# A change to a kernel

A Trainium2 kernel in raw Bass. Each change is traced through the code before it is run; then its result is given, and at the end why.

## The inputs

From the reference program:

~~~python
D_MODEL = 1024
BATCH = 1
SEQ = 256
DEPTH = 2
GRID_W = 64
CTX_LEN = 256
N_MIXERS = 4
HEAD_DIM = 64
ATTN_SCALE = HEAD_DIM ** -0.5
ROPE_THETA = 10000.0
NORM_EPS = 1e-6
Q_BLOCK = 128
N_MOD = 6
DA_HEADS = D_MODEL // (2 * HEAD_DIM)
NA_HEADS = D_MODEL // HEAD_DIM
NA_ROWS_MAX = 8
NA_COLS = 16
LRU_WIDTH = D_MODEL
LRU_BLOCK = 256
LRU_BLOCKS = LRU_WIDTH // LRU_BLOCK
LRU_CONV = 4
LRU_C = 8.0
GQA_Q_HEADS = D_MODEL // HEAD_DIM
GQA_KV_HEADS = GQA_Q_HEADS // 4
D_FF = 4 * D_MODEL
N_FOX = 6
N_DSA = 5
N_SB = 5
N_IDX_HEADS = 8
IDX_DIM = 64
TOPK_MAX = 256
N_MEM = 256
N_CA_HEADS = 4
CA_HEAD_DIM = 128
D_FF_2 = 2816
N_BRANCH = 3
HALF_STEP = 0.5
FGATE_BIAS_OFFSET = 3.0
FOX_W = N_FOX * HEAD_DIM
DSA_W = N_DSA * HEAD_DIM
SB_W = N_SB * HEAD_DIM
CA_W = N_CA_HEADS * CA_HEAD_DIM
IN_SPLITS = (3 * FOX_W, N_FOX, 3 * DSA_W, N_IDX_HEADS * IDX_DIM, IDX_DIM, N_IDX_HEADS, 3 * SB_W, N_BRANCH * D_MODEL)
_drawn_inputs = setup_inputs
def setup_inputs(seed=0):
    out = dict(first_inputs(seed))
    for name, value in second_inputs(seed + 1).items():
        if name != "x":
            out[name + "_2"] = value
    return out
def setup_inputs(seed=0):
    import zlib
    import numpy as np
    out = dict(_drawn_inputs(seed))
    spreads = {}
    factors = {'norm1_g': 6.374,
     'norm2_g': 3.005,
     'a_q_norm_g': 8.0,
     'a_k_norm_g': 8.0,
     'a_lambda_q1': 4.54,
     'a_lambda_k1': 5.833,
     'a_lambda_q2': 4.504,
     'a_lambda_k2': 5.464,
     'a_subln_g': 5.749,
     'b_q_norm_g': 8.0,
     'b_k_norm_g': 8.0,
     'b_rpb': 8.0,
     'ffn1_norm_2': 4.157,
     'mix_norm_2': 2.883,
     'b_fgate_2': 49.704,
     'ca_norm_2': 8.0,
     'mem_norm_2': 8.0,
     'ffn2_norm_2': 5.457,
     'final_norm_2': 7.895}
    for name, (base, spread) in spreads.items():
        noise = np.random.default_rng([zlib.crc32(name.encode()), seed]).standard_normal(out[name].shape)
        drawn = base * np.exp(spread * noise) if base else spread * noise
        out[name] = jnp.asarray(drawn.astype(out[name].dtype))
    for name, factor in factors.items():
        out[name] = (out[name] * factor).astype(out[name].dtype)
    return out
~~~

## The kernel

This version passes the check below. Parts that the changes do not touch are left out, as marked.

~~~python
import math
from contextlib import ExitStack
import numpy as np
import concourse.bass as bass
from concourse import mybir
F32 = mybir.dt.float32
F32R = mybir.dt.float32r
I32 = mybir.dt.int32
ALU = mybir.AluOpType
ACT = mybir.ActivationFunctionType
P = 128
D = 1024
KT = D // P
S = 256
CTX = slice(0, S)
LAT = slice(S, 2 * S)
ALL = slice(0, 2 * S)
DEPTH = 2
HEAD = 64
GRID_W = 64
FF1 = 4 * D
FF2 = 2816
N_MOD = 6
MOD_BLOCKS = N_MOD * D // 256
# ... lines 25 to 31 stand in the diff
NA_COLS, NA_ROWS_MAX = 16, 8
RPB_R, RPB_C = 2 * NA_ROWS_MAX - 1, 2 * NA_COLS - 1
N_FOX, N_DSA, N_SB, N_IDX = 6, 5, 5, 8
# ... lines 35 to 51 left out
RING = 3
SPLIT = 2
SLOT = 2048
ARENA = 225 * 1000
CHUNK = 4
BANKS = 4
MEMORY_CHUNK = 3
ROWS = {}
def _rows():
    n = 0
    for name, count in (("norm1", 16), ("norm2", 16), ("bmod", 96), ("ffn1", 16), ("mix", 16),
                        ("ca", 16), ("mem", 16), ("ffn2", 16), ("final", 8), ("aq", 1), ("ak", 1), ("bq", 1), ("bk", 1),
                        ("subln", 1)):
        ROWS[name] = n
        n += count
    return n
N_ROWS = _rows()
CONST = {}
def constant_pack():
    parts = []
    def put(name, a):
        full = np.zeros((P, a.shape[1]), np.float32)
        full[: a.shape[0]] = a
        CONST[name] = (sum(x.shape[1] for x in parts), a.shape[1])
        parts.append(full)
# ... lines 77 to 89 stand in the diff
            pb[b + i + 32, b + i] = -1.0
# ... lines 91 to 103 stand in the diff
    put("ncausal", np.where(t[None, None, :] <= tok[:, :, None], 0.0, NEG).reshape(P, 2 * S))
    qc, kc = p % GRID_W, t % GRID_W
    start = np.clip(qc - NA_COLS // 2, 0, GRID_W - NA_COLS)
# ... lines 107 to 138 stand in the diff
    def more(self, sem, n=1):
        self.count[sem.name] = self.count.get(sem.name, 0) + n
        return self.count[sem.name]
# ... lines 142 to 148 left out
NEAR_STEPS = [(pair, t) for pair in range(NA_HEADS // 2) for t in range(2)]
# ... lines 150 to 165 left out
def search_part(i):
    return divmod(i, 4) if i < 8 else None
# ... lines 168 to 176 stand in the diff
    ctx = ExitStack()
    with ctx:
        start = (nc.sbuf_base + 31) // 32 * 32
        here, where = [start], {}
        ctx.enter_context(nc.sbuf_tensor("arena", [P, ARENA // 4], F32))
        def over(name, shape, at, dt=F32):
# ... lines 183 to 190 left out
        def sem(name):
            sems[name] = ctx.enter_context(nc.semaphore(name))
            return sems[name]
        XT = place("XT", [P, KT, 2 * S])
# ... lines 195 to 198 left out
        BIG = place("BIG", [P, 14336])
# ... lines 200 to 206 left out
        con = place("con", [P, PACK.shape[1]])
        cols = place("cols", [P, N_ROWS])
        MOD = place("MOD", [P, DEPTH, N_MOD * KT, 2])
        AM = place("AM", [P, 2, KT, 2])
        gq = place("gq", [P, 6])
        lamt = place("lamt", [P, 8])
        bfg = place("bfg", [P, DEPTH, N_FOX])
        RS = place("RS", [P, 2 * S])
        RM = place("RM", [P, S])
        XQ = place("XQ", [P, 2, 2 * S])
# ... lines 217 to 222 left out
        TMP = place("TMP", [P, 2, 512])
# ... lines 224 to 238 left out
        def C(name):
            a, n = CONST[name]
            return con[:, a:a + n]
        def big(at, tiles, width):
            return BIG[:, at:at + tiles * width].rearrange("p (t n) -> p t n", n=width)
        xtok = big(0, 4, D)
        rowc = big(11264, 1, P)
        rowt = big(4096, 2, P)
# ... lines 247 to 255 stand in the diff
        bias = [(x if c < 2 else x.rearrange("p a b -> p (a b)")).rearrange("p (t h k) -> p t h k", t=2, h=4)
                for c, x in enumerate(bias)]
        FQ, FK, FV = big(0, 3, S), big(768, 3, S), big(1536, 2, FOX_W)
# ... lines 259 to 272 left out
        def bias_rows(c):
            out = []
            for t in range(2):
                for r in range(2):
                    at = 4 * c * RPB_R * RPB_C + (NA_ROWS_MAX - 1 - 2 * t - r) * RPB_C + NA_COLS - 1
# ... lines 278 to 286 left out
        O_AT = {"fox": 0, "dsa": 3, "sb": 6, "near": 0, "mem": 0}
        M_AT = (9, 10, 11, 12, 13, 14, 15, 8)
        pa = [ctx.enter_context(nc.psum_tensor(f"pa{i}", [P, 512], F32)) for i in range(BANKS)]
        pv = [ctx.enter_context(nc.psum_tensor(f"pv{i}", [P, 512], F32)) for i in range(BANKS)]
# ... lines 291 to 296 stand in the diff
        w_split = sem("w_split")
        t_ready = sem("t_ready")
        hi_ready = sem("hi_ready")
# ... lines 300 to 305 stand in the diff
        tok_in = sem("tok_in")
        mem_in = sem("mem_in")
# ... lines 308 to 311 left out
        c_ready = sem("c_ready")
# ... lines 313 to 321 left out
        lam_p = sem("lam_p")
        lam_e = sem("lam_e")
# ... lines 324 to 350 left out
        WHOLE = slice(0, P)
# ... lines 352 to 355 left out
            block_of(tiles, n, (0, tiles, 0, n, WHOLE, w[:, c0:c0 + n].rearrange("(t p) n -> p t n", p=P)), split=split)
        def by_columns(w, c0, c1, n=256, split=True):
# ... lines 358 to 364 stand in the diff
            if i == 0:
                by_columns(I["w_mod"][0], 0, FIRST_MOD * 256, 256, False)
                later = [columns_of_modulation(m) for m in range(LATER_MOD)]
# ... lines 368 to 394 left out
        def head_out(w, heads, last=slice(0, HEAD)):
# ... lines 396 to 452 left out
        done = {}
        def col(name, k, n=1):
            return cols[:, ROWS[name] + k:ROWS[name] + k + n]
# ... lines 456 to 483 left out
        for name, key in (("norm1", "norm1_g"), ("norm2", "norm2_g"), ("bmod", "b_mod"), ("ffn1", "ffn1_norm_2"),
                          ("mix", "mix_norm_2"), ("ca", "ca_norm_2"), ("mem", "mem_norm_2"), ("ffn2", "ffn2_norm_2"),
                          ("subln", "a_subln_g")):
            put_rows(name, I[key].rearrange("l (k p) -> (l k) p", p=P))
        put_rows("final", I["final_norm_2"].rearrange("(k p) -> k p", p=P))
        for name, key in (("aq", "a_q_norm_g"), ("ak", "a_k_norm_g"), ("bq", "b_q_norm_g"), ("bk", "b_k_norm_g")):
# ... lines 490 to 492 left out
        ROW_LOADS = len(row_loads)
# ... lines 494 to 496 left out
        block = ctx.enter_context(nc.Block())
        @block.tensor
        def _(pe):
            seen = Seen()
            state = {"block": 0, "raw": 0, "split": 0, "used": 0}
            def mm(o, lhsT, rhs, start, stop, full=None):
                m = nc.tensor.matmul(o, lhsT=lhsT, rhs=rhs, start=start, stop=stop)
                if full is not None:
                    m.then_inc(full, 1)
# ... lines 506 to 523 left out
            def used(pool, key, block=None):
                done[state["block"] if block is None else block] = (pool.full, pool.nth(key))
# ... lines 526 to 592 left out
            def norm(key, tcols):
                N = tcols.stop - tcols.start
                group(A, key, lambda b: b[:, 0:N],
                      [(C("ones")[:, 0:P], squares(k)[:, 0:N], lambda: pe.wait_ge(sq_ready, seen.more(sq_ready)))
                       for k in range(KT)])
            def turn_in(key, tok, tiles):
                for k in range(KT):
                    if V.taken():
                        pe.wait_ge(v_free, V.taken())
                    b = V.take((key, k))
                    for t in range(tiles):
                        turn(b[:, t * P:(t + 1) * P], tok[:, t, k * P:(k + 1) * P], v_full if t == tiles - 1 else None)
            def turn_rows(key, rows):
                if V.taken():
                    pe.wait_ge(v_free, V.taken())
# ... lines 608 to 655 stand in the diff
                        for m in range(2 if kind == "diff" else 1):
                            pairs = scores(*todo[i], m)
                            if V.taken():
                                pe.wait_ge(v_free, V.taken())
                            b = V.take((tag, "S", i, m))
                            for j, (q, k, *where) in enumerate(pairs):
                                last = j == len(pairs) - 1
# ... lines 663 to 720 left out
            def first_layer(i):
# ... lines 722 to 727 left out
                for j in range(order + 2):
                    if j < order:
                        if j % 2 == 0:
                            wh, wl = split_slot()
                            at = state["block"]
# ... lines 733 to 744 left out
                    if 0 <= j - 1 < order:
                        c = tiles[j - 1][1]
                        n = c.stop - c.start
                        pe.wait_ge(a_free, A.nth(("qk", i, j - 1)))
                        group(A, ("qs", i, j - 1), lambda b: b[:, 0:n], [(C("block"), SQ[:, (j - 1) % 2, 0:n], None)])
                    if j >= order:
                        tokens_major(A, ("v", i, j - order), split_slot(), CTX_TOKS + LAT_TOKS)
                    if j >= 2 and i == 0:
# ... lines 753 to 758 stand in the diff
                    if i == 0:
                        next_modulation(order + n)
                if i == 0:
                    pe.wait_ge(q_ready, seen.more(q_ready, order))
                    todo = units("diff")
                    pe.wait_ge(a_free, A.nth((("v", i, 3), 3)))
                    def head_sums(step_):
                        h = head_norm(step_, 8)
                        if h is not None:
                            pe.wait_ge(o_sq, seen.more(o_sq))
                            group(A, ("os", i, h), lambda b: b[:, 0:512], [(C("ones")[:, 0:P], SQ[:, h % 2, :], None)])
# ... lines 770 to 775 stand in the diff
                              lambda h, t: Va[:, t, h * P:(h + 1) * P], P, lambda h: slice(0, P), behind=head_sums)
                    N, tc = 512, ALL
                    src = ht(ALL)
# ... lines 779 to 782 left out
                else:
                    pe.wait_ge(qn_ready, seen.more(qn_ready, order))
                    pe.wait_ge(a_free, A.nth((("v", i, 3), 3)))
# ... lines 786 to 789 left out
                for n in range(4):
                    if n == 0 and i == 0:
# ... lines 792 to 797 stand in the diff
                        pe.wait_ge(mem_in, 16)
                        turn_in("m", memtok, 2)
# ... lines 800 to 810 left out
            def ffn(l, which):
# ... lines 812 to 826 left out
                for n in range(KT):
# ... lines 828 to 830 left out
                    for r in range(2):
# ... lines 832 to 842 left out
                        else:
                            m.then_inc(v_full, 1)
# ... lines 845 to 851 left out
            def rotate(tag, j, x):
                pe.wait_ge(a_free, A.nth((tag, j)))
# ... lines 854 to 859 stand in the diff
                section_values(("fv", l))
                tag = ("dsa", l)
# ... lines 862 to 868 left out
                pe.wait_ge(a_free, A.nth(((("dsa", l), "qk"), 2)))
# ... lines 870 to 1013 left out
        def _(act):
            seen = Seen()
            steps = [0]
            def step(ins):
                steps[0] += 1
                ins.then_inc(act_step, 1)
                act.wait_ge(act_step, steps[0])
            qn_base = [0]
            prepared = [0]
            def prepare(parts=(0, 1)):
                p = prepared[0]
                if p == len(splits):
                    return
                prepared[0] += parts[-1]
                i = splits[p]
                if parts[0] == 0:
                    act.wait_ge(w_ready[i % RING], loaded(i))
                    if p >= SPLIT:
                        full, value = done[splits[p - SPLIT]]
                        act.wait_ge(full, value)
                for half in parts:
                    for rows, a, b in halves_of(i)[half]:
                        ins = nc.scalar.activation(Wh[rows, p % SPLIT, a:b], ring[rows, i % RING, a:b], ACT.Copy)
                    ins.then_inc(w_hi, 1)
# ... lines 1038 to 1062 left out
            def shifted(shift, tcols, layer):
                for k in range(KT):
                    act.wait_ge(t_ready, seen.more(t_ready))
                    for half, w in halves(tcols):
                        ins = nc.scalar.activation(HTh[:, k, half], TMP[:, k % 2, half], ACT.Identity,
                                                   bias=MOD[:, layer, shift * KT + k, w:w + 1])
                    ins.then_inc(hi_ready, 1)
            def norm(key, tcols, root, shift=None, mean=XQ[:, 0, :], split=False, layer=0, rest=False):
                N = tcols.stop - tcols.start
                act.wait_ge(a_full, A.nth(key))
                b = A.bank(key)
                inverse_root(root[:, 0:N], mean[:, 0:N], b[:, 0:N], D)
                if rest:
                    prepare((1,))
                if shift is not None:
                    shifted(shift, LAT if key == ("n1", 1) else tcols, layer)
                elif split:
                    for k in range(KT):
                        rounded(quarter(HTh, X_AT + k), TMP[:, k % 2, 0:S])
            def halves(tcols):
                return [x for x in ((CTX, 1), (LAT, 0)) if tcols in (x[0], ALL)]
            def copy(key, dst, src, scale=1.0, func=ACT.Copy):
# ... lines 1085 to 1102 stand in the diff
                    if i < len(todo):
                        n = todo[i][2]
                        for m in range(maps):
                            act.wait_ge(v_free, V.nth((tag, "S", i, m)))
                            nc.scalar.activation(Pb[:, i % 3 * 2 + m, 0:n], Lb[:, i % 2 * 2 + m, 0:n], ACT.Exp,
                                                 bias=nm[:, i % 2, m:m + 1], scale=-1.0,
# ... lines 1109 to 1115 left out
            def near_attention(tag):
                for s in range(len(NEAR_STEPS) + 2):
                    if s < len(NEAR_STEPS):
                        for m in range(2):
                            act.wait_ge(v_free, V.nth((tag, "S", s, m)))
                            nc.scalar.activation(Pb[:, s % 3 * 2 + m, :], Lb[:, s % 2 * 2 + m, :], ACT.Exp,
                                                 bias=nm[:, s % 2, m:m + 1], scale=-1.0,
# ... lines 1123 to 1126 left out
            def first_layer(i):
                if i == 0:
# ... lines 1129 to 1138 stand in the diff
                for j in range(len(tiles) + 1):
                    if i and 1 <= j <= KT:
                        act.wait_ge(ct_ready, j)
                        nc.scalar.activation(HTh[:, j - 1, CTX], TMP[:, (j - 1) % 2, CTX], ACT.Copy).then_inc(ch_rounded, 1)
                    for t in ((0, 1) if j == 0 else (j,) if 1 < j < len(tiles) else ()):
                        dst, c, _ = tiles[t]
                        n = c.stop - c.start
                        act.wait_ge(a_full, A.nth(("qk", i, t)))
# ... lines 1147 to 1149 left out
                        nc.scalar.activation(SQ[:, t % 2, 0:n], made, ACT.Square).then_inc(a_free, 1)
                        if t % 2:
                            prepare()
                    if j >= 1:
                        c = tiles[j - 1][1]
                        n = c.stop - c.start
                        act.wait_ge(a_full, A.nth(("qs", i, j - 1)))
                        b = A.bank(("qs", i, j - 1))
# ... lines 1158 to 1173 stand in the diff
                        h = head_norm(step_, 7)
                        if h is not None:
                            act.wait_ge(v_free, V.nth((("att", i), "O", 4 * h + 3)))
                            nc.scalar.activation(SQ[:, h % 2, :], Oa[:, h, :], ACT.Square).then_inc(o_sq, 1)
                        h = head_norm(step_, 9)
                        if h is not None:
# ... lines 1180 to 1188 stand in the diff
                        if h is not None:
                            rounded(HTh[:, h, :], TMP[:, h % 2, :])
# ... lines 1191 to 1381 left out
                attention(("mem", l), "mem", units("mem"), after=lambda i: queries((2, 3)) if i == 1 else None)
                scaled_block(("co", l))
# ... lines 1384 to 1399 stand in the diff
                ffn(l, 1)
                mixer(l)
# ... lines 1402 to 1408 left out
        def _(dve):
# ... lines 1410 to 1412 left out
            def step(ins):
                steps[0] += 1
                ins.then_inc(dve_step, 1)
                dve.wait_ge(dve_step, steps[0])
            def halves(tcols):
                return [x for x in ((CTX, 1), (LAT, 0)) if tcols in (x[0], ALL)]
            def copy_in(key, dst, src, lo=None):
                dve.wait_ge(v_full, V.nth(key))
                b = V.bank(key)
                ins = v.tensor_copy(dst, src(b))
                if lo is not None:
                    step(ins)
                    ins = v.tensor_tensor(lo, src(b), dst.bitcast(F32), ALU.subtract)
                ins.then_inc(v_free, 1)
            prepared = [0]
            def prepare(parts=(0, 1)):
                p = prepared[0]
                if p == len(splits):
                    return
                prepared[0] += parts[-1]
                i = splits[p]
                for half in parts:
                    dve.wait_ge(w_hi, 2 * p + half + 1)
                    for rows, a, b in halves_of(i)[half]:
                        ins = v.tensor_tensor(Wl[rows, p % SPLIT, a:b], ring[rows, i % RING, a:b],
                                              Wh[rows, p % SPLIT, a:b].bitcast(F32), ALU.subtract)
                    ins.then_inc(w_split, 1)
# ... lines 1440 to 1443 left out
            def turn_in(key, tiles):
                for k in range(KT):
                    copy_in((key, k), XT[:, k, 0:tiles * P], lambda b: b[:, 0:tiles * P])
            def parameters():
                dve.wait_ge(const_in, 16)
                dve.wait_ge(small_in, SMALL_LOADS * 16)
                step(v.tensor_tensor_reduce(lamj, lamv[:, 0, :], lamv[:, 1, :], 1.0, 0.0, ALU.mult, ALU.add, lamt[:, 0:1]))
                v.tensor_tensor_reduce(lamj, lamv[:, 2, :], lamv[:, 3, :], 1.0, 0.0, ALU.mult, ALU.add,
                                       lamt[:, 1:2]).then_inc(lam_p, 1)
                for j in range(2):
                    n = min(P, N_ROWS - j * P)
                    copy_in(("rows", j), cols[:, j * P:j * P + n], lambda b: b[:, 0:n])
# ... lines 1456 to 1480 stand in the diff
                    for w in range(2):
                        step(v.scalar_tensor_tensor(AM[:, which, :, w], MOD[:, i, at * KT:(at + 1) * KT, w], 1.0,
# ... lines 1483 to 1487 left out
            def root(key, r, N, mean=XQ[:, 0, :]):
                dve.wait_ge(a_free, A.nth(key))
                newton(r[:, 0:N], mean[:, 0:N], NT[:, 0:N])
            def normed(terms, shift):
                for k in range(KT + 1):
                    if k < KT:
                        for half, gain, r in terms:
                            ins = v.scalar_tensor_tensor(TMP[:, k % 2, half], XT[:, k, half], gain(k), r, ALU.mult, ALU.mult)
# ... lines 1496 to 1516 left out
            def norm(key, name, k0):
                root(key, RS, S)
                normed_quarters(LAT, lambda k: col(name, k0 + k), RS[:, 0:S], X_AT)
# ... lines 1520 to 1538 left out
            def zeros(n):
                z = C("zero")
                return bass.AP(tensor=z.tensor, offset=z.offset, ap=[list(z.ap[0]), [0, n]])
# ... lines 1542 to 1604 left out
            def rotated(x, m, key, cos, sin):
# ... lines 1606 to 1608 left out
                v.tensor_tensor(T2[0:m, :], b[0:m, 0:S], sin[0:m, :], ALU.mult).then_inc(v_free, 1)
                dve.wait_ge(v_free, V.nth(key))
                v.tensor_tensor(x, T1[0:m, :], T2[0:m, :], ALU.add).then_inc(q_ready, 1)
                dve.wait_ge(q_ready, seen.more(q_ready))
            def first_layer(i):
# ... lines 1614 to 1616 left out
                else:
                    gains(1, 0, 1)
# ... lines 1619 to 1624 stand in the diff
                    normed([(LAT, lambda k: AM[:, 0, k, 0:1], RS[:, LAT])], lambda k, half: MOD[:, i, k, 0:1])
                    prepare((1,))
                tiles = qk_tiles(i)
                for j in range(len(tiles) + 1):
                    if j < len(tiles):
# ... lines 1630 to 1634 left out
                        dve.wait_ge(a_free, A.nth(("qs", i, j)))
# ... lines 1636 to 1639 left out
                    if i == 0 and j >= 1:
                        rotated(tiles[j - 1][0][:, LAT], P, ("qr", i, j - 1), C("cos"), C("sin"))
                for _ in range(4 if i else 2):
# ... lines 1643 to 1649 stand in the diff
                        if h is not None:
                            r = RQ[:, h % 2, :]
                            dve.wait_ge(a_free, A.nth(("os", i, h)))
# ... lines 1653 to 1659 left out
                            prepare()
                    attention(("att", i), "diff", todo, lambda h, t, n: zeros(n), 1.0,
# ... lines 1662 to 1668 stand in the diff
                    near_attention(("att", i))
                    N, tc = S, LAT
# ... lines 1671 to 1869 left out
            def cross(l):
# ... lines 1871 to 1878 left out
                for k in range(KT):
                    residual(lambda k: (("co", l), k), 1.0, [k])
# ... lines 1881 to 1886 stand in the diff
                magic = 1.5 * 2.0 ** 23
                step(v.tensor_scalar(T1, T2, 1.0 / (2 * pi), None, ALU.mult))
# ... lines 1889 to 1896 left out
                cos, sin = C("cos"), C("sin")
# ... lines 1898 to 1915 left out
        def _(pool):
# ... lines 1917 to 1920 left out
            def step(ins):
                steps[0] += 1
                ins.then_inc(pool_step, 1)
                pool.wait_ge(pool_step, steps[0])
            def context_norm():
# ... lines 1926 to 1933 left out
                for k in range(KT + 1):
                    if k < KT:
# ... lines 1936 to 1939 left out
                        g.tensor_scalar(u, u, AM[:, 0, k, 1:2], MOD[:, 1, k, 1:2], ALU.mult, ALU.add).then_inc(ct_ready, 1)
# ... lines 1941 to 1945 left out
            nc.gpsimd.memset(cT, 0.0).then_inc(c_zero, 1)
            for tile, p0, n, lo, hi, src in row_loads:
                pool.dma_start(rowt[p0:p0 + n, tile, lo:hi], src).then_inc(rows_in, 16)
# ... lines 1949 to 1955 stand in the diff
                for dst, src in bias_rows(c):
# ... lines 1957 to 1979 left out
                        nc.gpsimd.tensor_tensor(z, z, C("before"), ALU.mult).then_inc(z_one, 1)
# ... lines 1981 to 1984 left out
                        nc.gpsimd.tensor_tensor(w, w, C("before"), ALU.mult).then_inc(z_att, 1)
# ... lines 1986 to 1990 left out
        def _(sp):
            sp.dma_start(con[:, 0:P], I["pack"][:, 0:P]).then_inc(ident_in, 16)
            sp.dma_start(rowc[0:KT, 0, :], I["c"].rearrange("l (k p) -> (l k) p", p=P)).then_inc(cond_in, 16)
            sp.dma_start(rowc[KT:2 * KT, 0, :], I["c_ctx"].rearrange("(k p) -> k p", p=P)).then_inc(cond_in, 16)
            for i, (_, tiles, width, parts) in enumerate(blocks):
                if i >= RING:
                    if blocks[i - RING][0]:
                        sp.wait_ge(w_split, 2 * (splits.index(i - RING) + 1))
                    else:
                        full, value = done[i - RING]
                        sp.wait_ge(full, value)
# ... lines 2002 to 2007 stand in the diff
                        for dst, src in bias_rows(c):
                            sp.dma_start(dst, src).then_inc(bias_late[c - 2], 16)
            sp.wait_ge(a_free, A.nth(("out", 1, 1)))
            sp.dma_start(out[0].rearrange("(t p) d -> p t d", p=P), otok[:, :, :]).then_inc(out_done, 16)
            sp.wait_ge(out_done, 16)
# ... lines 2013 to 2033 left out
~~~

## The check

Each version is built for the chip and then run in the instruction-level simulator with its race detector on. The run must end, and the outputs must be finite and agree with the reference within bounds. A version can fail by a data race, a semaphore race, a deadlock, NaN or inf, wrong values, a read of memory that it has not written, or a refusal by the build. The simulator fills memory that was never written with NaN and refuses most reads of bytes that still belong to an earlier tile.

## Change 1, to the kernel above

~~~diff
--- before.py
+++ after.py
@@ -25,7 +25,6 @@
 FIRST_MOD = 2 * D // 256
 LATER_MOD = DEPTH * MOD_BLOCKS - FIRST_MOD
 QK_MOD = 20
-X_AFTER = 2
 EPS = 1e-6
 DA_HEADS = D // (2 * HEAD)
 NA_HEADS = D // HEAD
@@ -77,13 +76,22 @@
     p = np.arange(P)
     put("ident", np.eye(P))
     put("ones", np.ones((P, S)))
-    put("minus", -np.ones((P, P)))
     put("block", (p[:, None] // HEAD == p[None, :] // HEAD) * 1.0)
     pa = np.zeros((P, P))
     for i in range(0, P, 2):
         pa[i + 1, i] = -1.0
         pa[i, i + 1] = 1.0
     put("pairs", pa)
+    t = np.arange(S)
+    nf = HEAD // 4
+    inv = np.float32(10000.0) ** (-np.arange(nf, dtype=np.float32) / np.float32(nf))
+    ang = np.concatenate([(t // GRID_W).astype(np.float32)[:, None] * inv, (t % GRID_W).astype(np.float32)[:, None] * inv], -1)
+    pair = (p % HEAD) // 2
+    put("cos", np.cos(ang.astype(np.float32)).T[pair])
+    put("sin", np.sin(ang.astype(np.float32)).T[pair])
+    put("zero", np.zeros((P, 1)))
+    put("eps", np.full((P, 1), EPS))
+    put("minus", -np.ones((P, P)))
     pb = np.zeros((P, P))
     for b in range(0, P, HEAD):
         for i in range(HEAD // 2):
@@ -91,13 +99,6 @@
             pb[b + i, b + i + 32] = 1.0
     put("halves", pb)
     put("later", (p[:, None] > p[None, :]) * 1.0)
-    t = np.arange(S)
-    nf = HEAD // 4
-    inv = np.float32(10000.0) ** (-np.arange(nf, dtype=np.float32) / np.float32(nf))
-    ang = np.concatenate([(t // GRID_W).astype(np.float32)[:, None] * inv, (t % GRID_W).astype(np.float32)[:, None] * inv], -1)
-    pair = (p % HEAD) // 2
-    put("cos", np.cos(ang.astype(np.float32)).T[pair])
-    put("sin", np.sin(ang.astype(np.float32)).T[pair])
     tok = np.stack([p, p + P], 1)
     put("upto", (p[:, None] <= p[None, :]) * 1.0)
     put("before", (tok[:, :, None] < t[None, None, :]).reshape(P, 2 * S) * 1.0)
@@ -107,32 +108,36 @@
     inside = (kc[None, :] >= start[:, None]) & (kc[None, :] < start[:, None] + NA_COLS)
     back = p // GRID_W * GRID_W + GRID_W - 1 - qc
     put("ncol", np.where(inside, 0.0, NEG)[back])
-    put("zero", np.zeros((P, 1)))
-    put("fold", (p[:, None] % 32 == np.arange(2)[None, :]) * 1.0)
-    put("eps", np.full((P, 1), EPS))
     half = HEAD // 2
     freq = np.power(np.float32(10000.0), -np.arange(half, dtype=np.float32) * np.float32(2.0 / HEAD)).astype(np.float32)
     put("freq", freq[p % half][:, None])
     return np.concatenate(parts, 1).astype(np.float32)
 PACK = constant_pack()
+LATE_CONST = CONST["minus"][0]
 class Pool:
     def __init__(self, banks, full, free):
         self.banks, self.full, self.free = banks, full, free
         self.n, self.emptied, self.where = 0, 0, {}
+        self.width, self.order, self.last = BANKS, [], {}
+    def following(self):
+        return (self.order[-1] + 1) % self.width if self.order else 0
     def take(self, key):
         assert key not in self.where, key
         t = self.where[key] = self.n
         self.n += 1
-        return self.banks[t % BANKS]
+        at = self.following()
+        self.order.append(at)
+        self.last[at] = t
+        return self.banks[at]
     def taken(self):
-        return max(0, self.n - BANKS + 1)
+        return self.last.get(self.following(), -1) + 1
     def nth(self, key):
         return self.where[key] + 1
     def bank(self, key):
         t = self.where[key]
         assert t == self.emptied, (key, t, self.emptied)
         self.emptied += 1
-        return self.banks[t % BANKS]
+        return self.banks[self.order[t]]
 class Seen:
     def __init__(self):
         self.count = {}
@@ -168,9 +173,13 @@
 def modulation_step(i):
     places = (0, 1, 3, 5, 6)
     n = QK_MOD + i // 8 * 5 + (places.index(i % 8) if i % 8 in places else -99)
-    return n if QK_MOD <= n <= LATER_MOD else None
-def later_modulation(m):
-    return divmod(FIRST_MOD + m, MOD_BLOCKS)
+    return n if QK_MOD <= n < LATER_MOD else None
+MOD_GROUPS = ((0, FIRST_MOD), (FIRST_MOD, 16), (FIRST_MOD + 16, 16), (FIRST_MOD + 32, 8))
+MOD_COPIED = {18: 2, 32: 3}
+MOD_FOLDED = {18: 2, 34: 3}
+MOD_ADDED = {2: 1, 23: 2, 36: 3}
+def modulation_group(n):
+    return next((g, n - first) for g, (first, count) in enumerate(MOD_GROUPS) if first <= n < first + count)
 HEAD_NORM_STEPS = 4 * DA_HEADS + 9
 OUT_SPLITS = (4 * DA_HEADS + 2, 4 * DA_HEADS + 6)
 def program(nc, I, out):
@@ -247,9 +256,9 @@
         lamv = big(4352, 4, HEAD)
         lamj = BIG[:, 4608:4608 + HEAD]
         posi = over("posi", [P, S], where["BIG"] + 4 * 12032, I32)
-        modrow = big(5120, FIRST_MOD, 256)
         modtwo = big(12288, 2, 256)
-        cT = big(12800, KT, 32)
+        cT = big(12800, KT, 64)
+        fold = BIG[:, 13312:13344]
         Qa, Ka, Va = big(0, 8, 512), big(4096, 8, 512), big(8192, 4, D)
         Qn = big(0, 8, S)
         bias = [BIG[:, 2048:4096], BIG[:, 12288:14336], HTf[:, 4:8, :], Oa[:, 4:8, :]]
@@ -291,6 +300,7 @@
         a_full, a_free = sem("a_full"), sem("a_free")
         v_full, v_free = sem("v_full"), sem("v_free")
         A, V = Pool(pa, a_full, a_free), Pool(pv, v_full, v_free)
+        mod_sum = pa[BANKS - 1]
         w_ready = [sem(f"w_ready{i}") for i in range(RING)]
         w_used = sem("w_used")
         w_hi = sem("w_hi")
@@ -300,6 +310,11 @@
         lo_ready = sem("lo_ready")
         ident_in = sem("ident_in")
         const_in = sem("const_in")
+        const_late = sem("const_late")
+        mod_used = sem("mod_used")
+        mod_copied = sem("mod_copied")
+        mod_folded = sem("mod_folded")
+        mod_free = sem("mod_free")
         small_in = sem("small_in")
         cond_in = sem("cond_in")
         rows_in = sem("rows_in")
@@ -358,7 +373,7 @@
             for c in range(c0, c1, n):
                 columns(w, c, n, split)
         def columns_of_modulation(m):
-            layer, n = later_modulation(m)
+            layer, n = divmod(FIRST_MOD + m, MOD_BLOCKS)
             return I["w_mod"][layer], n * 256
         def first_weights(i):
             w = I["a_w_qkv" if i == 0 else "b_w_qkv"][0]
@@ -608,48 +623,44 @@
                 n = rows.shape[0]
                 m = nc.tensor.transpose(V.take(key)[:, 0:n], rows, C("ident")[0:n, 0:n])
                 m.then_inc(v_full, 1)
-            def condition_rows(pool, key):
+            def modulation_block(n):
                 w = raw_slot()
-                if pool.taken():
-                    pe.wait_ge(pool.free, pool.taken())
-                b = pool.take(key)
+                g, at = modulation_group(n)
+                if g and at == 0:
+                    pe.wait_ge(mod_copied, g)
+                last = at == MOD_GROUPS[g][1] - 1
                 for k in range(KT):
                     j = k % 4
-                    m = nc.tensor.matmul(b[32 * j:32 * j + 32, 0:256], lhsT=cT[:, k, :], rhs=w[:, k, :],
-                                         start=k < 4, stop=k >= 4)
-                m.then_inc(pool.full, 1)
-                used(pool, key)
+                    m = nc.tensor.matmul(mod_sum[32 * j:32 * j + 32, 0:256], lhsT=cT[:, k, 30 - 2 * at:62 - 2 * at],
+                                         rhs=w[:, k, :], start=at == 0 and k < 4, stop=last and k >= 4)
+                m.then_inc(mod_used, 1)
+                done[state["block"]] = (mod_used, n + 1)
+            def fold_group(g):
+                pe.wait_ge(mod_copied, g + 1)
+                if g:
+                    pe.wait_ge(mod_free, g)
+                n = 2 * MOD_GROUPS[g][1]
+                for j in range(2):
+                    mm(mod_sum[:, 256 + 32 * j:256 + 32 * j + n], modtwo[:, g % 2, j * P:(j + 1) * P], fold[:, 0:n],
+                       True, True, mod_folded if j else None)
             def modulation(i):
+                A.width = BANKS - 1
                 pe.wait_ge(v_free, V.nth("cond"))
-                for n in range(FIRST_MOD):
-                    condition_rows(V, ("modr", i, n))
-                    if n == X_AFTER:
-                        pe.wait_ge(const_in, 16)
-                        pe.wait_ge(rows_in, ROW_LOADS * 16)
-                        for j in range(2):
-                            turn_rows(("rows", j), rowt[0:min(P, N_ROWS - j * P), j, :])
-                        pe.wait_ge(tok_in, 4 * 16)
-                        turn_in("x", xtok, 4)
-                    if n == X_AFTER + 3:
-                        norm(("n1", i), ALL)
-                if V.taken():
-                    pe.wait_ge(v_free, V.taken())
-                b = V.take(("mod", i))
-                pe.wait_ge(v_free, V.nth(("modr", i, FIRST_MOD - 1)))
-                for n in range(2 * KT):
-                    mm(b[:, 2 * n:2 * n + 2], modrow[:, n // 2, n % 2 * P:n % 2 * P + P], C("fold"), True, True,
-                       v_full if n == 2 * KT - 1 else None)
+                pe.wait_ge(tok_in, 4 * 16)
+                turn_in("x", xtok, 4)
+                for n in range(2):
+                    modulation_block(n)
+                pe.wait_ge(const_in, 16)
+                norm(("n1", i), ALL)
+                modulation_block(2)
+                pe.wait_ge(rows_in, ROW_LOADS * 16)
+                for j in range(2):
+                    turn_rows(("rows", j), rowt[0:min(P, N_ROWS - j * P), j, :])
+                for n in range(3, FIRST_MOD):
+                    modulation_block(n)
+                fold_group(0)
             def next_modulation(n):
-                if n < LATER_MOD:
-                    condition_rows(A, ("modr", n))
-                if n:
-                    pe.wait_ge(a_free, A.nth(("modr", n - 1)))
-                    if A.taken():
-                        pe.wait_ge(a_free, A.taken())
-                    b = A.take(("modt", n - 1))
-                    for j in range(2):
-                        mm(b[:, 2 * j:2 * j + 2], modtwo[:, (n - 1) % 2, j * P:(j + 1) * P], C("fold"), True, True,
-                           a_full if j else None)
+                modulation_block(FIRST_MOD + n)
             def attention(tag, kind, todo, scores, values, dv, o_rows, also=lambda i: None, behind=lambda i: None):
                 for i in range(len(todo) + 3):
                     if i < len(todo):
@@ -753,6 +764,8 @@
                         pe.wait_ge(qn_ready, seen.more(qn_ready))
                         group(V, ("qr", i, j - 2), lambda b: b[:, 0:S], [(C("pairs"), tiles[j - 2][0][:, LAT], None)])
                     if i == 0:
+                        if j == order:
+                            fold_group(1)
                         next_modulation(j)
                 for n in range(2, 4):
                     tokens_major(A, ("v", i, n), split_slot(), CTX_TOKS + LAT_TOKS)
@@ -770,6 +783,8 @@
                         n = modulation_step(step_)
                         if n is not None:
                             next_modulation(n)
+                        if step_ in MOD_FOLDED:
+                            fold_group(MOD_FOLDED[step_])
                     attention(("att", i), "diff", todo,
                               lambda h, t, n, m: [(Qa[m * HEAD:(m + 1) * HEAD, h, t * P:(t + 1) * P],
                                                    Ka[m * HEAD:(m + 1) * HEAD, h, 0:n])],
@@ -792,6 +807,9 @@
                         linear(V, ("o", i), 0, (0, P), src, N, True, between=last_sums)
                     else:
                         linear(V, ("o", i), 2 * n, (0, P), src, N)
+                if i == 0:
+                    pe.wait_ge(mod_free, len(MOD_GROUPS))
+                    A.width = BANKS
                 norm(("n2", i), tc)
                 for c in range(FF1 // P // CHUNK + 1):
                     if i == DEPTH - 1 and c == MEMORY_CHUNK:
@@ -854,6 +872,7 @@
                 n = x.shape[0]
                 group(V, (tag, j, "r"), lambda b: b[0:n, 0:S], [(C("halves")[0:n, 0:n], x, None)])
             def mixer(l):
+                pe.wait_ge(const_late, 16)
                 norm(("mix", l), LAT)
                 for n in range(3):
                     linear(A, ("fqk", l), 2 * n, (0, P), hx, S, n == 0)
@@ -1085,18 +1104,12 @@
                 act.wait_ge(a_full, A.nth(key))
                 b = A.bank(key)
                 nc.scalar.activation(dst, src(b), func, scale=scale).then_inc(a_free, 1)
-            def next_modulation(n):
-                if n < LATER_MOD:
-                    copy(("modr", n), modtwo[:, n % 2, :], lambda b: b[:, 0:256])
-                if n:
-                    act.wait_ge(a_full, A.nth(("modt", n - 1)))
-                    b = A.bank(("modt", n - 1))
-                    layer, block = later_modulation(n - 1)
-                    for j in range(2):
-                        t = 2 * block + j
-                        ins = nc.scalar.activation(MOD[:, layer, t, :], b[:, 2 * j:2 * j + 2], ACT.Identity,
-                                                   bias=col("bmod", layer * N_MOD * KT + t))
-                    ins.then_inc(a_free, 1)
+            def copy_group(g):
+                first, count = MOD_GROUPS[g]
+                act.wait_ge(mod_used, first + count)
+                if g >= 2:
+                    act.wait_ge(mod_folded, g - 1)
+                nc.scalar.activation(modtwo[:, g % 2, :], mod_sum[:, 0:256], ACT.Copy).then_inc(mod_copied, 1)
             def attention(tag, kind, todo, also=lambda i: None, after=lambda i: None):
                 maps = 2 if kind == "diff" else 1
                 for i in range(len(todo) + 2):
@@ -1129,10 +1142,13 @@
                     log_exp_table()
                     for k in range(KT):
                         square(k, ALL, ("x", k))
+                    act.wait_ge(const_in, 16)
                     norm(("n1", i), ALL, RS)
-                    for _ in range(SPLIT):
-                        prepare()
+                    prepare()
                     shifted(0, ALL, i)
+                    prepare()
+                    act.wait_ge(lam_p, seen.more(lam_p))
+                    nc.scalar.activation(lamt[:, 2:4], lamt[:, 0:2], ACT.Exp).then_inc(lam_e, 1)
                 else:
                     norm(("n1", i), ALL, RS, 0, mean=PT[:, 1, :], layer=i, rest=True)
                 tiles = qk_tiles(i)
@@ -1158,16 +1174,14 @@
                         if j >= 3:
                             act.wait_ge(qn_ready, qn_base[0] + j - 2)
                         inverse_root(RQ[:, (j - 1) % 2, 0:n], XQ[:, (j - 1) % 2, 0:n], b[:, 0:n], HEAD)
-                    if i == 0 and j < len(tiles):
-                        next_modulation(j)
+                if i == 0:
+                    copy_group(1)
                 qn_base[0] += len(tiles)
                 for n in range(4):
                     for t in range(4):
                         copy((("v", i, n), t), Va[:, t, n * 256:(n + 1) * 256], lambda b: b[:, 0:256])
                     if i or n < 2:
                         prepare()
-                    if i == 0:
-                        next_modulation(len(tiles) + n)
                 if i == 0:
                     todo = units("diff")
                     def head_norms(step_):
@@ -1180,9 +1194,8 @@
                             act.wait_ge(a_full, A.nth(("os", i, h)))
                             b = A.bank(("os", i, h))
                             inverse_root(RQ[:, h % 2, :], XQ[:, h % 2, :], b[:, 0:512], P)
-                        n = modulation_step(step_ - 1)
-                        if n is not None:
-                            next_modulation(n)
+                        if step_ in MOD_COPIED:
+                            copy_group(MOD_COPIED[step_])
                         if step_ in OUT_SPLITS:
                             prepare()
                         h = head_norm(step_, 11)
@@ -1384,16 +1397,13 @@
             src = [I[x][0].rearrange("(t p) d -> p t d", p=P) for x in ("ctx", "x")]
             for t in range(4):
                 nc.scalar.dma_start(xtok[:, t, :], src[t // 2][:, t % 2, :]).then_inc(tok_in, 16)
-            nc.scalar.dma_start(con[:, P:], I["pack"][:, P:]).then_inc(const_in, 16)
+            nc.scalar.dma_start(con[:, P:LATE_CONST], I["pack"][:, P:LATE_CONST]).then_inc(const_in, 16)
             act.wait_ge(v_full, V.nth("cond"))
             b = V.bank("cond")
             act.wait_ge(c_zero, 1)
-            nc.scalar.activation(cT[:, :, 0], b[:, 0:KT], ACT.Silu).then_inc(c_ready, 1)
+            nc.scalar.activation(cT[:, :, 30], b[:, 0:KT], ACT.Silu).then_inc(c_ready, 1)
             act.wait_ge(c_ready, 1)
-            nc.scalar.activation(cT[:, :, 1], b[:, KT:2 * KT], ACT.Silu).then_inc(v_free, 1)
-            act.wait_ge(const_in, 16)
-            act.wait_ge(lam_p, seen.more(lam_p))
-            nc.scalar.activation(lamt[:, 2:4], lamt[:, 0:2], ACT.Exp).then_inc(lam_e, 1)
+            nc.scalar.activation(cT[:, :, 31], b[:, KT:2 * KT], ACT.Silu).then_inc(v_free, 1)
             for i in range(DEPTH):
                 first_layer(i)
             for l in range(DEPTH):
@@ -1456,25 +1466,35 @@
                 dve.wait_ge(v_free, V.nth(("rows", 1)))
                 for j, (name, f) in enumerate((("aq", SCALE), ("ak", 1.0), ("bq", SCALE), ("bk", 1.0), ("subln", 1.0 - LAM_INIT))):
                     step(v.tensor_scalar(gq[:, j:j + 1], col(name, 0), f, None, ALU.mult))
+            def mixing_factor():
                 dve.wait_ge(lam_e, seen.more(lam_e))
                 step(v.tensor_tensor(lamt[:, 4:5], lamt[:, 3:4], lamt[:, 2:3], ALU.subtract))
                 step(v.tensor_scalar(lamt[:, 5:6], lamt[:, 4:5], -LAM_INIT, None, ALU.add))
+            def add_group(g):
+                first, count = MOD_GROUPS[g]
+                layer, block = divmod(first, MOD_BLOCKS)
+                bias_ = ROWS["bmod"] + layer * N_MOD * KT
+                dve.wait_ge(mod_folded, g + 1)
+                for j in range(2):
+                    for w in range(2):
+                        at, end = 2 * block + j, 2 * (block + count)
+                        ins = v.tensor_tensor(MOD[:, layer, at:end:2, w],
+                                              mod_sum[:, 256 + 32 * j + w:256 + 32 * j + 2 * count:2],
+                                              cols[:, bias_ + at:bias_ + end:2], ALU.add)
+                ins.then_inc(mod_free, 1)
+                dve.wait_ge(mod_free, g + 1)
             def modulation():
-                for n in range(FIRST_MOD):
-                    copy_in(("modr", 0, n), modrow[:, n, :], lambda b: b[:, 0:256])
-                    if n == X_AFTER:
-                        parameters()
-                        turn_in("x", 4)
-                    if n == X_AFTER + 4:
-                        root(("n1", 0), RS, 2 * S)
-                for _ in range(SPLIT):
-                    prepare()
-                dve.wait_ge(v_full, V.nth(("mod", 0)))
-                b = V.bank(("mod", 0))
-                n = 2 * KT
-                v.tensor_tensor(MOD[:, 0, 0:n, 0], b[:, 0:2 * n:2], col("bmod", 0, n), ALU.add)
-                v.tensor_tensor(MOD[:, 0, 0:n, 1], b[:, 1:2 * n:2], col("bmod", 0, n), ALU.add).then_inc(v_free, 1)
-                dve.wait_ge(v_free, V.nth(("mod", 0)))
+                dve.wait_ge(ident_in, 16)
+                step(v.tensor_tensor(fold, con[:, 0:32], con[:, 32:64], ALU.add))
+                step(v.tensor_tensor(fold, fold, con[:, 64:96], ALU.add))
+                step(v.tensor_tensor(fold, fold, con[:, 96:128], ALU.add))
+                turn_in("x", 4)
+                root(("n1", 0), RS, 2 * S)
+                parameters()
+                dve.wait_ge(mod_used, FIRST_MOD)
+                v.tensor_copy(modtwo[:, 0, :], mod_sum[:, 0:256]).then_inc(mod_copied, 1)
+                prepare()
+                add_group(0)
             def gains(i, *norms):
                 for which in norms:
                     name, at = (("norm1", 1), ("norm2", 4))[which]
@@ -1619,6 +1639,7 @@
                     v.tensor_copy(gq[:, 5:6], gq[:, 4:5]).then_inc(am_ready, 1)
                 if i == 0:
                     norm_mod(("n1", i), ALL, 0, i)
+                    prepare()
                 else:
                     dve.wait_ge(a_free, A.nth(("n1", i)))
                     newton(RS[:, LAT], PT[:, 1, LAT], NT[:, LAT])
@@ -1643,7 +1664,10 @@
                     prepare()
                 if i == 0:
                     todo = units("diff")
+                    mixing_factor()
                     def head_norms(step_):
+                        if step_ in MOD_ADDED:
+                            add_group(MOD_ADDED[step_])
                         if step_ == OUT_SPLITS[0]:
                             prepare()
                         h = head_norm(step_, 10)
@@ -1662,7 +1686,6 @@
                               lambda h, t: (slice(0, P), Oa[:, h, t * P:(t + 1) * P]), head_norms)
                     for step_ in range(len(todo) + 3, HEAD_NORM_STEPS):
                         head_norms(step_)
-                    dve.wait_ge(a_free, A.nth(("modt", LATER_MOD - 1)))
                     gains(0, 1)
                     N, tc = 512, ALL
                 else:
@@ -1881,6 +1904,7 @@
                     follow((("co", l), k), "ffn2", l, k)
             def angles():
                 pi = math.pi
+                dve.wait_ge(const_late, 16)
                 dve.wait_ge(pos_in, 16)
                 step(v.tensor_copy(T1, posi[:, :]))
                 step(v.tensor_scalar(T2, T1, C("freq"), None, ALU.mult))
@@ -1949,7 +1973,7 @@
             for j, name in enumerate(("a_lambda_q1", "a_lambda_k1", "a_lambda_q2", "a_lambda_k2")):
                 pool.dma_start(lamv[:, j, :], spread(I[name], [[1, HEAD]])).then_inc(small_in, 16)
             pool.dma_start(bfg[:, :, :], spread(I["b_fgate_2"], [[N_FOX, DEPTH], [1, N_FOX]])).then_inc(small_in, 16)
-            pool.wait_ge(const_in, 16)
+            pool.wait_ge(const_late, 16)
             pool.wait_ge(v_free, V.nth((("dn", 0, FF1 // P // CHUNK - 1), KT - 1)))
             context_norm()
             for c in range(2):
@@ -2002,6 +2026,8 @@
                 slot = ring[:, i % RING, 0:tiles * width].rearrange("p (t n) -> p t n", n=width)
                 for t0, m, c0, n, rows, src in parts:
                     sp.dma_start(slot[rows, t0:t0 + m, c0:c0 + n], src).then_inc(w_ready[i % RING], 16)
+                if i == FIRST_MOD + 1:
+                    sp.dma_start(con[:, LATE_CONST:], I["pack"][:, LATE_CONST:]).then_inc(const_late, 16)
                 if i in late_bias:
                     sp.wait_ge(a_full, A.nth((("v", 1, 3), 3)))
                     for c in (2, 3):
~~~

### Trace

1. Hunks in order.
- Constants: `X_AFTER` and the pack's `fold` go. The pack is reordered and split at `LATE_CONST = CONST["minus"][0]`.
- `Pool` gains `width`, `order`, `last`.
- `modulation_step` uses `<`. New tables: `MOD_GROUPS`, `MOD_COPIED`, `MOD_FOLDED`, `MOD_ADDED`.
- `modrow` goes, `cT` widens to 64 columns, `fold = BIG[:, 13312:13344]`.
- `mod_sum = pa[3]`. New semaphores: `const_late`, `mod_used`, `mod_copied`, `mod_folded`, `mod_free`.
- PE: `modulation_block`, `fold_group`, reordered `modulation`, A's width 3 then 4, `mixer` waits on `const_late`.
- ACT: `copy_group`, a shorter `const_in` load, Silu into `cT` columns 30 and 31, the lambda Exp moved.
- DVE: `mixing_factor`, `add_group`, `fold` built, one `prepare()` moved, the "modt" wait removed, `angles` waits on `const_late`.
- Pool waits on `const_late`. SP loads the late pack after block 9.

2. Counts. `FIRST_MOD` = 8, `MOD_BLOCKS` = 24, `LATER_MOD` = 40. The groups are (0,8), (8,16), (24,16), (40,8). They total 48, and none crosses the layer boundary at 24. The diff attention has 32 units (`4 * h + 3`, 8 heads), so steps 0..34. `next_modulation` runs for j = 0..`order`+1 and then `order`+2, `order`+3, so `QK_MOD` = 20 gives `order` = 16. Block n = FIRST_MOD + m: m = 15 (block 23) is issued at j = 15, and `fold_group(1)` follows at j = 16. Steps 0,1,3,5,6 give m = 20..24, steps 8..14 give 25..29, steps 16,17,19,21,22 give 30..34, steps 24..30 give 35..39. Step 32 gives 40, which `<` drops. Group 2 ends at m = 31, step 17, and group 3 begins at step 19. The counts agree.

3. Pool. With width 3, `following()` gives banks 0,1,2,0, and `taken()` is the last user's index + 1, or 0 for an unused bank. The printed `modulation` sets `A.width = BANKS - 1` before `norm(("n1", i), ALL)`. After `A.width = BANKS`, `last` has no entry for bank 3, so its first take has no `a_free` wait. `pe.wait_ge(mod_free, len(MOD_GROUPS))`, value 4, stands directly before the widening and covers it. A take depends on the release of the take three before it. At j the takes are qk j, then qs j-1, with the "modr" and "modt" takes removed. Take qk 2 needs qs 0 released, which ACT does right after its Squares of qk 0 and qk 1. That order runs.

4. Shapes. `cT[:, k, 30 - 2 * at:62 - 2 * at]` is 30:62 at at = 0 and 0:32 at at = 15, always 32 columns. Columns 30 and 31 land on output rows 2·at and 2·at+1, and the rest are zeros from the `memset(cT, 0.0)`. `cT` spans 12800..13312, `fold` 13312..13344, `modtwo` 12288..12800, all disjoint. `fold` sums four 32-column slices of `ident`, so fold[p, c] = 1 where p % 32 = c. This adds the four quadrant partial sums. In `add_group(1)`, with block 8, `MOD[:, 0, 16:48:2, w]` has 16 elements, as does `mod_sum[:, 256 + w:288:2]`. Column 2·at + w of half j belongs to tile 2(block + at) + j. One input is in PSUM and one in SBUF, which is legal.

5. Written-bits. `start=at == 0 and k < 4` starts each quadrant once per group. Does a fold's `start=True` clear an open group? The Trainium skill, "PSUM — Partial Sum Buffer", states that a first matmul clears the bits of the whole bank on the quadrants it writes. `fold_group(0)` precedes block 8. `fold_group(1)` at j = 16 precedes block 24. Fold 2 at step 18 falls between m = 31 and m = 32. Fold 3 at step 34 is after everything. No open group is hit. The second fold matmul clears only bits, and the first one's data stays.

6. Bank 3 against ACT's copies. `copy_group(g)` waits `mod_used >= first + count`. PE's next write there is `fold_group(g)`, behind `mod_copied >= g + 1`. Could ACT's copy of group 2 meet DVE's `add_group(1)` on the same bank? The copy is at ACT step 18 and the add at DVE step 2. ACT's Exp of a later step waits `v_free` for scores that DVE releases after step 2, and `add_group` ends in `dve.wait_ge(mod_free, g + 1)`. The pairs 23 and 32 are ordered the same way.

7. Bank 3 against DVE's `add_group`. After `fold_group(0)`, DVE runs `prepare()`, waits `mod_folded >= 1`, and reads `mod_sum[:, 256:304]` on all 128 partitions. PE's next write is block 8 at j = 0, into `mod_sum[:, 0:256]`, with only `pe.wait_ge(mod_copied, g)`, already met. At j = 0 the qk matmuls come first. They read the normed activations, which depend on `MOD` through `shifted`, so `add_group(0)` has probably finished. Lines 733 to 744 are left out.

8. Group 1 differs. `fold_group(1)` is at j = 16, and DVE's `add_group(1)` is at attention step 2. Between them PE writes blocks 24..27 before attention, then m = 20, 21 at steps 0, 1 and m = 22 at step 3, all to columns 0:256 of the same bank. `modulation_block` never waits on `mod_free`. The writes up to step 1 are likely behind DVE's waits on `v_full`. At step 3, PE has issued scores 4 and then block 30. DVE's step 2 needs only earlier PE work, so `add_group(1)` and block 30 need an edge from DVE's step 2 to PE's step 3. `V.taken()` reaches four takes back, to work of step 3 or earlier. Whether that release comes before or after DVE's `head_norms(2)` is in lines 663 to 720 and 1542 to 1604, left out. The bytes are disjoint, 0:256 against 256:320. The same skill page states that two engines on one bank and quadrant collide even at disjoint columns. Steps 2 and 23 are both steps without a modulation block, but blocks follow at steps 3 and 24. This stays open as a possible bank conflict.

9. Semaphores. `mod_copied` gets 1 from DVE, then 2..4 from ACT. ACT's first increment follows `mod_used >= 24`, which follows PE's wait for `mod_copied >= 1`. Is there a cycle at fold 1? ACT's `copy_group(1)` follows its j loop, which needs qs 15. PE issues qs 15 at j = 16 before the fold. It also issues four ("v", 0) tiles on A first, whose copies ACT makes only after `copy_group(1)`.

10. That last point, by hand. At j = 16 the takes are qs 15, then v0 tiles 0..3 through `tokens_major`. With width 3, tile 2 reuses the bank of qs 15, and tile 3 needs tile 0 released. ACT copies tile 0 after `copy_group(1)`, which needs only `mod_used >= 24`, met at j = 15. ACT proceeds, so no cycle forms. PE's rotation group waits on `qn_ready` from DVE, which needs only qs 14.

11. Moved reads. `norm` reads `ones` behind `pe.wait_ge(const_in, 16)`, and ACT waits `const_in` before `eps`. `fold` is written in stepped DVE instructions before DVE's `mod_copied` increment, which `fold_group(0)` awaits. `fold` overlaps `posi` (12032..12288)? It does not. `lam_e`: ACT's Exp follows `shifted`, and DVE waits only before attention. The removed "modt" wait is replaced by `add_group(3)` at step 36, below 41, before `gains(0, 1)`. `ncol` is late, and its reader is left out. `const_late` waits are printed for `mixer`, `angles` and Pool.

12. Weighing. Counts, bits and wait cycles close. The riskiest new access is `add_group(1)` or `add_group(2)` reading bank 3 near PE's blocks at steps 3 and 24. Its bytes are disjoint, the overwrite is closed by `pe.wait_ge(mod_free, g)` in `fold_group`, and the bank ordering rests on `V.taken()`. No fault is certain from the printed lines. A pass is forecast narrowly, with a bank race the next most likely result.

Verdict before the run: it passes the check (chance of passing: 52 in 100).

### Result

The version failed with a data race.

~~~text
PsumBankConflict: PSUM bank conflict (core 0): DVE READ(pa3) and the earlier PE WRITE(pa3) both use PSUM bank 3, partitions 0-31, and nothing orders them: the earlier instruction is PE instruction #1090 and engine DVE is only synchronized with PE instructions through #1085.
Prior Instruction I-1358 :  PE Matmult out=[dt.float32@pa3_set:[[512, 32], [1, 256]]] in=[dt.float32@ring_59_set+5120:[[6144, 128], [1, 256]], dt.float32@BIG_54_set+13076:[[14336, 128], [1, 32]]] start_tensor_calc=False stop_tensor_calc=False tile_size=(128, 32) tile_position=(0, 0) 
Current Instruction I-24349 : DVE TensorTensor wait:S[mod_folded]>=2 out=[dt.float32@MOD_64_set+32:[[192, 128], [4, 16]]] in=[dt.float32@pa3_set+256:[[512, 128], [2, 16]], dt.float32@cols_63_set+48:[[221, 128], [2, 16]]] op=AluOpType.add 
~~~

## Trying a fix

Step 8 found the missing `mod_free` wait. PE #1090, `BIG` offset 13076, is k = 4, at = 5: block 29, m = 21, step 1. `add_group(1)` knows PE only through #1085. Each group's first block must wait; the adds must move earlier, since waiting for DVE's step 2 would deadlock.

~~~diff
--- before.py
+++ after.py
@@ -178,5 +178,5 @@
 MOD_COPIED = {18: 2, 32: 3}
 MOD_FOLDED = {18: 2, 34: 3}
-MOD_ADDED = {2: 1, 23: 2, 36: 3}
+MOD_ADDED = {19: 2, 36: 3}
 def modulation_group(n):
     return next((g, n - first) for g, (first, count) in enumerate(MOD_GROUPS) if first <= n < first + count)
@@ -629,4 +629,5 @@
                 if g and at == 0:
                     pe.wait_ge(mod_copied, g)
+                    pe.wait_ge(mod_free, g)
                 last = at == MOD_GROUPS[g][1] - 1
                 for k in range(KT):
@@ -1659,4 +1660,6 @@
                         v.scalar_tensor_tensor(x[:, 0:n], x[:, 0:n], g, r, ALU.mult, ALU.mult).then_inc(qn_ready, 1)
                         dve.wait_ge(qn_ready, seen.more(qn_ready))
+                    if i == 0 and j == len(tiles):
+                        add_group(1)
                     if i == 0 and j >= 1:
                         rotated(tiles[j - 1][0][:, LAT], P, ("qr", i, j - 1), C("cos"), C("sin"))
~~~

Blocks 8, 24 and 40 now wait for the preceding add, so bank 3 alternates between its users in one chain. `add_group(1)` stands before DVE's rotation 15, whose PE group comes only at j = 17, after block 24. `add_group(2)` at step 19 likely needs PE only through step 18, where fold 2 stands. The main risk is a wait cycle through the left-out attention lines, or a separate fault elsewhere that the conflict hid. Chance of passing: 75 in 100.

The patched version passed the check.

The run confirms that ordering the adds against the blocks clears the conflict; the patched version was not run on a chip. The patch cures the fault and keeps the shared accumulation in bank 3. PE now holds blocks 8, 24 and 40 until DVE has added the group before. "Each group's first block must wait" is too wide, since `if g` excludes group 0. The forecast for step 19 guesses at left-out lines. No run tested the step 19 move or block 8's wait alone.

## Why change 1 failed

The rule, from the message and from the Trainium skill, "PSUM — Partial Sum Buffer", which agree: two engines on one bank and quadrant must be ordered, even at disjoint columns. Before the change, each folded result went to a bank taken from a pool, guarded by that pool's semaphores: `v_full` and `v_free` for the first blocks, `a_full` and `a_free` for the later ones.

A chip would be harmed whenever the two overlap: the skill page reports a collision error and wrong read data (not run on a chip).

The trace in hindsight. Step 8 found the bank and the reader, then dismissed the real writer: "The writes up to step 1 are likely behind DVE's waits on `v_full`." That was assumed, and the message shows it false for block 29. The printed `modulation_block` has one increment, `m.then_inc(mod_used, 1)`, and never increments `v_full`. DVE's only printed `mod_used` wait is `dve.wait_ge(mod_used, FIRST_MOD)`, value 8. The block is issued inside `head_sums`, passed as `behind=head_sums`, so a `v_full` count raised ahead of it cannot cover it. The step tested only the later block 30.

Step 12 is therefore false in "the bank ordering rests on `V.taken()`": that wait holds PE behind DVE and cannot hold DVE's read behind block 29. It also counted "bytes are disjoint" toward a pass, against the rule cited in step 8.

Step 3 has a slip that does not bear on the failure: "Take qk 2 needs qs 0 released" is false. The takes run n1, qk 0, qk 1, qs 0, qk 2, so the take three before qk 2 is qk 0, and qs 0 is the one that qk 3 needs.

The second suspect was `add_group(2)` at step 23 among group 3's blocks (not run). In the patched version block 40 waits on `mod_free`, and the add stands at step 19.

To carry over. When a change keeps a finished result in a PSUM bank and quadrant where matmuls go on accumulating, check each read by another engine both ways: a wait that covers the last matmul before it, and a wait that holds the next one back. A wait on a semaphore raised before those matmuls does not cover them, and disjoint columns give no protection.
